# A change to a kernel

A Trainium2 kernel in Tile. Each change is traced through the code before it is run; then its result is given, and at the end why.

## The inputs

From the reference program:

~~~python
D_MODEL = 1024
BATCH = 1
SEQ = 512
DEPTH = 2
A_HEADS = 4
A_KDIM = 128
A_VDIM = 128
A_CHUNK = 64
B_GROUPS = 4
B_GDIM = 128
B_CHUNK = 128
C_QHEADS = 8
C_KVHEADS = 2
C_HDIM = 64
C_WINDOW = 128
C_BLOCK = 128
ROPE_THETA = 500000.0
ROPE_DIM = C_HDIM // 4
N_BRANCH = 3
D_FF = 4 * D_MODEL
EPS = 1e-6
A_KW = A_HEADS * A_KDIM
A_VW = A_HEADS * A_VDIM
B_W = B_GROUPS * B_GDIM
C_QW = C_QHEADS * C_HDIM
C_KVW = C_KVHEADS * C_HDIM
BRANCH_W = A_VW
SPLIT_SIZES = (A_KW, A_VW, A_KW, A_KW, A_VW, B_W, B_W, C_QW, C_KVW, C_KVW, N_BRANCH * D_MODEL)
D_IN = sum(SPLIT_SIZES)
kernel_name = 'hybrid_hgrn2_gmlp_swa_encoder'
_drawn_inputs = setup_inputs
def setup_inputs(seed: int = 0) -> dict:
    key = jax.random.key(seed)
    ks = jax.random.split(key, 14)
    f32 = jnp.float32
    def nrm(k, shape, scale):
        return jax.random.normal(k, shape, f32) * scale
    return {
        'x': nrm(ks[0], (BATCH, SEQ, D_MODEL), 1.0),
        'w_in': nrm(ks[1], (DEPTH, D_MODEL, D_IN), D_MODEL ** -0.5),
        'ln1': 1.0 + nrm(ks[2], (DEPTH, D_MODEL), 0.02),
        'lb_logits': nrm(ks[3], (DEPTH, 2, A_KW), 0.5),
        'a_norm': 1.0 + nrm(ks[4], (DEPTH, A_VDIM), 0.02),
        'w_s': nrm(ks[5], (DEPTH, B_GROUPS, B_CHUNK, B_CHUNK), B_CHUNK ** -0.5),
        'b_s': 1.0 + nrm(ks[6], (DEPTH, B_GROUPS, B_CHUNK), 0.1),
        'sink': nrm(ks[7], (DEPTH, C_QHEADS), 0.5),
        'w_br': nrm(ks[8], (DEPTH, N_BRANCH, BRANCH_W, D_MODEL), BRANCH_W ** -0.5),
        'w_out': nrm(ks[9], (DEPTH, D_MODEL, D_MODEL), D_MODEL ** -0.5),
        'ln2': 1.0 + nrm(ks[10], (DEPTH, D_MODEL), 0.02),
        'w_up': nrm(ks[11], (DEPTH, D_MODEL, D_FF), D_MODEL ** -0.5),
        'w_down': nrm(ks[12], (DEPTH, D_FF, D_MODEL), D_FF ** -0.5),
        'final_norm': 1.0 + nrm(ks[13], (D_MODEL,), 0.02),
    }
def setup_inputs(seed=0):
    import zlib
    import numpy as np
    out = dict(_drawn_inputs(seed))
    spreads = {}
    factors = {}
    for name, (base, spread) in spreads.items():
        noise = np.random.default_rng([zlib.crc32(name.encode()), seed]).standard_normal(out[name].shape)
        drawn = base * np.exp(spread * noise) if base else spread * noise
        out[name] = jnp.asarray(drawn.astype(out[name].dtype))
    for name, factor in factors.items():
        out[name] = (out[name] * factor).astype(out[name].dtype)
    return out
~~~

## The kernel

This version passes the check below.

~~~python
import numpy as np
import concourse.bass as bass
from concourse import mybir
F32 = mybir.dt.float32
F32R = mybir.dt.float32r
U8 = mybir.dt.uint8
AF = mybir.ActivationFunctionType
ALU = mybir.AluOpType
P = 128
S = 512
D = 1024
KT = D // P
DEPTH = 2
NH = 4
EPS = 1e-6
CW = 1024
GA = 0.044715
GC = 0.7978845608028654
NEG = -3.0e38
LEVELS = [1, 2, 4, 8, 16, 32, 64, 128, 256]
A_Q, A_I, A_FF, A_FB, A_G, B_U, B_V = [i * 512 for i in range(7)]
C_Q, C_K, C_V, G_Z = 3584, 4096, 4224, 4352
def ap_of(t, off, dims):
    return bass.AP(tensor=t.tensor, offset=t.offset + off, ap=[t.ap[0]] + dims)
def trunk(tc, xT, ws, vec, bsb, snk, wst, rope, cmask, amask, ident, out):
    nc = tc.nc
    ctr = [0]
    pools = []
    def pool(**kw):
        p = tc.tile_pool(**kw)
        pools.append(p)
        return p.__enter__()
    cst = pool(name="cst", bufs=1)
    sb = pool(name="sb", bufs=1)
    ps = pool(name="ps", bufs=4, space=bass.MemoryType.PSUM)
    dram = pool(name="dram", bufs=1, space=bass.MemoryType.DRAM)
    NT = 50
    def nm(s):
        ctr[0] += 1
        return f"{s}_{ctr[0]}"
    def T(name, dt=F32, w=S, shape=None):
        return sb.tile(shape or [P, w], dt, tag="t", bufs=NT, name=nm(name))
    def Z2(name):
        return sb.tile([P, 2, S], F32, tag="z2", bufs=4, name=nm(name))
    def SM(name, w):
        return sb.tile([P, w], F32, tag="sm", bufs=12, name=nm(name))
    def PM(name="pm"):
        return ps.tile([P, S], F32, tag="m", bufs=3, name=nm(name))
    def PSD(name="pd"):
        return ps.tile([P, S], F32, tag="s", bufs=3, name=nm(name))
    def PSC(name="pc"):
        return ps.tile([P, S], F32, tag="c", bufs=2, name=nm(name))
    def CT(name, w=3 * P):
        return sb.tile([P, 3 * P], F32, tag="ct", bufs=10, name=nm(name))
    hp = tc.high_priority
    cnt = [0]
    def const(src, shape, dt=F32, name=None, eng=None):
        t = cst.tile(shape, dt, name=name)
        (eng or nc.scalar).dma_start(t, src)
        return t
    vec_t = const(vec, [P, 58], name="vec_t")
    id_t = const(ident, [P, P], name="id_t")
    rope_t = const(rope, [P, 2, S], name="rope_t", eng=nc.gpsimd)
    cmask_t = const(cmask, [P, 3 * P], name="cmask_t", eng=nc.gpsimd)
    amask_t = cst.tile([P, 7 * P], U8, name="amask_t")
    for i in range(2):
        w = slice(i * 448, (i + 1) * 448)
        am = T("am")
        nc.gpsimd.dma_start(am[:, 0:448], amask[:, w])
        nc.vector.tensor_copy(amask_t[:, w], am[:, 0:448])
    snk_t = const(bass.AP(tensor=snk.tensor, offset=snk.offset, ap=[[0, P], [1, 16]]), [P, 16], name="snk_t", eng=nc.gpsimd)
    bsb_t = const(bass.AP(tensor=bsb.tensor, offset=bsb.offset, ap=[[0, P], [1, 1024]]), [P, 2, 4, P], name="bsb_t", eng=nc.gpsimd)
    ones_t = cst.tile([P, 1], F32, name="ones_t")
    nc.vector.memset(ones_t, 1.0)
    onep_t = cst.tile([P, 1], F32, name="onep_t")
    nc.vector.memset(onep_t, 1.0)
    mhalf_t = cst.tile([P, 4], F32, name="mhalf_t")
    nc.vector.memset(mhalf_t, -0.5)
    def ln_ap(which, l, kt):
        c = {"ln1": 0, "ln2": 16, "fn": 32}[which] + (l * 8 if which != "fn" else 0) + kt
        return vec_t[:, c:c + 1]
    def anorm_ap(l):
        return vec_t[:, 40 + l:41 + l]
    def wload():
        i = cnt[0]
        cnt[0] += 1
        with hp():
            raw = sb.tile([P, CW], F32, tag="wr", bufs=3, name=nm("wr"))
            nc.sync.dma_start(raw, ws[i])
            hi = sb.tile([P, CW], F32R, tag="wh", bufs=3, name=nm("wh"))
            nc.scalar.copy(hi, raw)
            lo = sb.tile([P, CW], F32R, tag="wl", bufs=3, name=nm("wl"))
            nc.vector.tensor_tensor(lo, raw, hi.bitcast(F32), ALU.subtract)
        return hi, lo
    def mm3(pt, whi, wlo, xhi, xlo, first, last):
        nc.tensor.matmul(pt, whi, xhi, start=first, stop=False)
        nc.tensor.matmul(pt, whi, xlo, start=False, stop=False)
        nc.tensor.matmul(pt, wlo, xhi, start=False, stop=last)
    def proj(xs, name, w=None, koff=0, nk=KT):
        hi, lo = w if w is not None else wload()
        pt = PM(name)
        for k in range(nk):
            c = slice((koff + k) * P, (koff + k + 1) * P)
            mm3(pt, hi[:, c], lo[:, c], xs[k][0], xs[k][1], k == 0, k == nk - 1)
        return pt
    def proj_tok(xs):
        for hf in range(2):
            pts = [PM() for _ in range(2)]
            for j in range(2):
                hi, lo = wload()
                for k4 in range(4):
                    k = 4 * j + k4
                    c = slice(k4 * 256, (k4 + 1) * 256)
                    for t in range(4):
                        tt = slice(t * P, (t + 1) * P)
                        pt = pts[t // 2][:, (t % 2) * 256:(t % 2 + 1) * 256]
                        xh, xl = xs[k][0][:, tt], xs[k][1][:, tt]
                        nc.tensor.matmul(pt, xh, hi[:, c], start=k == 0 and t % 2 == 0, stop=False)
                        nc.tensor.matmul(pt, xl, hi[:, c], start=False, stop=False)
                        nc.tensor.matmul(pt, xh, lo[:, c], start=False, stop=k == 7 and t % 2 == 1)
            for t in range(4):
                yield hf, t, pts[t // 2][:, (t % 2) * 256:(t % 2 + 1) * 256]
    def split(src, hi, lo, scale=None):
        if scale is None:
            nc.scalar.copy(hi, src)
            nc.vector.tensor_tensor(lo, src, hi.bitcast(F32), ALU.subtract)
        else:
            nc.scalar.activation(hi, src, AF.Copy, scale=scale)
            nc.vector.scalar_tensor_tensor(lo, src, scale, hi.bitcast(F32), ALU.mult, ALU.subtract)
    def colsum(acc):
        pt = PSD("cs")
        for j in range(4):
            nc.tensor.matmul(pt[:, j:j + 1], acc[:, j * P:(j + 1) * P], ones_t, start=True, stop=True)
        return pt
    def rstd_c(pt, n):
        t = SM("ms", 4)
        nc.vector.tensor_scalar(t, pt[:, 0:4], 1.0 / n, EPS, ALU.mult, ALU.add)
        r = SM("rs", 4)
        nc.gpsimd.tensor_tensor(r, t, mhalf_t, ALU.pow)
        return r
    def bcast(c):
        pt = PSD("bc")
        for j in range(4):
            nc.tensor.matmul(pt[:, j * P:(j + 1) * P], ap_of(c, j, [[0, P]]), id_t, start=True, stop=True)
        return pt
    class Norm:
        pass
    def norm_begin(which, l):
        n = Norm()
        n.which, n.l, n.acc, n.xs, n.k = which, l, None, [], 0
        return n
    def norm_add(n, xt, do_split=True):
        k = n.k
        n.k += 1
        if do_split:
            hi, lo = T("xh", F32R), T("xl", F32R)
            split(xt, hi, lo, ln_ap(n.which, n.l, k))
            n.xs.append((hi, lo))
        sq = T("sq")
        nc.scalar.activation(sq, xt, AF.Square)
        if n.acc is None:
            n.acc = sq
        else:
            a = T("sqa")
            nc.vector.tensor_tensor(a, n.acc, sq, ALU.add)
            n.acc = a
    def norm_end(n, square=False):
        rc = rstd_c(colsum(n.acc), D)
        n.rc = rc
        src = rc
        if square:
            src = SM("r2", 4)
            nc.vector.tensor_tensor(src, rc, rc, ALU.mult)
        pt = bcast(src)
        n.rb = T("rb")
        nc.scalar.copy(n.rb, pt)
    def lower_bounds():
        a, b = vec_t[:, 42:50], vec_t[:, 50:58]
        V = nc.vector
        m = SM("lb", 8)
        V.tensor_tensor(m, a, b, ALU.max)
        ea, eb = SM("lb", 8), SM("lb", 8)
        V.tensor_tensor(ea, a, m, ALU.subtract)
        V.tensor_tensor(eb, b, m, ALU.subtract)
        nc.scalar.activation(ea, ea, AF.Exp)
        nc.scalar.activation(eb, eb, AF.Exp)
        s = SM("lb", 8)
        V.tensor_tensor(s, ea, eb, ALU.add)
        V.reciprocal(s, s)
        V.tensor_tensor(ea, ea, s, ALU.mult)
        V.tensor_tensor(eb, eb, s, ALU.mult)
        lb = SM("lb", 8)
        V.tensor_tensor(lb, ea, eb, ALU.add)
        V.tensor_tensor(lb, lb, ea, ALU.subtract)
        om = SM("lb", 8)
        V.tensor_scalar(om, lb, -1.0, 1.0, ALU.mult, ALU.add)
        res = []
        for i, src in enumerate((om, lb)):
            g, z = SM("lb", 8), SM("lb", 8)
            V.tensor_scalar(z, src, 0.0, -1.0e30, ALU.is_le, ALU.mult)
            V.tensor_scalar(g, src, 1e-38, None, ALU.max)
            nc.scalar.activation(g, g, AF.Ln)
            r = cst.tile([P, 8], F32, name=f"lbr{i}")
            V.tensor_tensor(r, g, z, ALU.add)
            res.append(r)
        dl = cst.tile([P, 8], F32, name="lbd")
        V.tensor_tensor(dl, res[0], res[1], ALU.subtract)
        return res[0], res[1], dl
    def a_gates(l, h, z2, lbs):
        ex = sb.tile([P, 4, S], F32, tag="ex", bufs=2, name=nm("ex"))
        nc.gpsimd.memset(ex[:, 0], 0.0)
        nc.gpsimd.memset(ex[:, 2], 0.0)
        lfo = [ex[:, 3], ex[:, 1]]
        e = Z2("ga")
        nc.scalar.activation(e, z2, AF.Abs)
        nc.scalar.activation(e, e, AF.Exp, scale=-1.0)
        nc.scalar.activation(e, e, AF.Ln, bias=onep_t[:, 0:1])
        key = Z2("key")
        if l == 0:
            for d in range(2):
                nc.vector.scalar_tensor_tensor(lfo[d], z2[:, d], 0.0, e[:, d], ALU.min, ALU.subtract)
                nc.vector.tensor_tensor(key[:, d], lfo[d], z2[:, d], ALU.subtract)
        else:
            l1p, llb, dl = lbs
            u = e
            nc.vector.scalar_tensor_tensor(u, z2, 0.0, e, ALU.min, ALU.subtract)
            for d in range(2):
                c = slice(d * 4 + h, d * 4 + h + 1)
                nc.vector.scalar_tensor_tensor(key[:, d], u[:, d], l1p[:, c], z2[:, d], ALU.add, ALU.subtract)
                nc.scalar.activation(z2[:, d], u[:, d], AF.Abs, bias=dl[:, c])
                nc.vector.tensor_scalar(u[:, d], u[:, d], l1p[:, c], llb[:, c], ALU.add, ALU.max)
            nc.scalar.activation(z2, z2, AF.Exp, scale=-1.0)
            nc.scalar.activation(z2, z2, AF.Ln, bias=onep_t[:, 0:1])
            for d in range(2):
                nc.vector.tensor_tensor(lfo[d], u[:, d], z2[:, d], ALU.add)
        nc.scalar.activation(key, key, AF.Exp)
        return ex, key
    def a_head(l, h, ex, key, q, vt):
        at = sb.tile([P, 4, S], F32, tag="at", bufs=1, name=nm("at"))
        adiag = ap_of(at, 0, [[5 * P, 4], [1, P]])
        def attn(kk, qq):
            pt = PSD("at")
            for st in range(4):
                c = slice(st * P, (st + 1) * P)
                nc.tensor.matmul(pt[:, c], kk(st), qq[:, c], start=True, stop=True)
            return pt
        def put(pt, mi):
            mk = ap_of(amask_t, mi * P, [[0, 4], [1, P]])
            nc.vector.copy_predicated(adiag, mk, pt.rearrange("p (a b) -> p a b", a=4))
        for li, L in enumerate(LEVELS):
            nb = 256 // L
            shp = "p (b h i) -> p b h i"
            e_k = ap_of(ex, 0, [[2 * L, nb], [2 * S + L, 2], [1, L]])
            e_q = ap_of(ex, S, [[2 * L, nb], [2 * S + L, 2], [1, L]])
            kk = ap_of(key, 0, [[2 * L, nb], [S + L, 2], [1, L]])
            qt = T("qt")
            nc.scalar.activation(qt.rearrange(shp, b=nb, h=2), e_q, AF.Exp)
            nc.vector.tensor_tensor(qt, qt, q, ALU.mult)
            kt_ = T("kt")
            if L == 1:
                nc.vector.tensor_copy(kt_.rearrange(shp, b=nb, h=2), kk)
            else:
                nc.scalar.activation(kt_.rearrange(shp, b=nb, h=2), e_k, AF.Exp)
                k4 = kt_.rearrange(shp, b=nb, h=2)
                nc.vector.tensor_tensor(k4, k4, kk, ALU.mult)
            if L <= 64:
                pt = attn(lambda st: kt_[:, st * P:(st + 1) * P], qt)
                if L == 1:
                    nc.scalar.copy(adiag, pt.rearrange("p (a b) -> p a b", a=4))
                    dg = T("dg")
                    nc.gpsimd.tensor_tensor(dg, key[:, 0], key[:, 1], ALU.add)
                    pt = attn(lambda st: dg[:, st * P:(st + 1) * P], q)
                    put(pt, 0)
                else:
                    put(pt, li)
            elif L == 128:
                pt = PSD("at")
                for st in range(4):
                    o = (st ^ 1) * P
                    nc.tensor.matmul(pt[:, st * P:(st + 1) * P], kt_[:, st * P:(st + 1) * P], qt[:, o:o + P], start=True, stop=True)
                nc.scalar.copy(ap_of(at, P, [[10 * P, 2], [3 * P, 2], [1, P]]), pt.rearrange("p (a b c) -> p a b c", a=2, b=2))
            else:
                for half in range(2):
                    pt = PSD("at")
                    o = (1 - half) * 256
                    for i in range(2):
                        st = half * 2 + i
                        nc.tensor.matmul(pt[:, i * 256:(i + 1) * 256], kt_[:, st * P:(st + 1) * P], qt[:, o:o + 256], start=True, stop=True)
                    nc.scalar.copy(ap_of(at, half * 2 * S + o, [[S, 2], [1, 256]]), pt.rearrange("p (a b) -> p a b", a=2))
            if L < 256:
                d = [[2 * L, nb], [1, L]]
                z = [[2 * L, nb], [0, L]]
                X, R, Y, PP = 0, S, 2 * S, 3 * S
                for o_, i_ in ((X, PP + 2 * L - 1), (PP + L, PP + L - 1), (Y + L, R), (R, R + L)):
                    nc.vector.tensor_tensor(ap_of(ex, o_, d), ap_of(ex, o_, d), ap_of(ex, i_, z), ALU.add)
        po = PSD("av")
        for st in range(4):
            nc.tensor.matmul(po, vt[st][:, h * P:(h + 1) * P], at[:, st], start=st == 0, stop=st == 3)
        o = T("ao")
        nc.scalar.copy(o, po)
        sq = T("asq")
        nc.scalar.activation(sq, po, AF.Square)
        rc = rstd_c(colsum(sq), P)
        rb = bcast(rc)
        on = T("on")
        nc.vector.scalar_tensor_tensor(on, o, anorm_ap(l), rb, ALU.mult, ALU.mult)
        return on
    n1 = norm_begin("ln1", 0)
    for k in range(KT):
        t = T("x")
        nc.scalar.dma_start(t, xT[:, k])
        norm_add(n1, t)
    norm_end(n1)
    lbs = lower_bounds()
    xsrc = xT
    xspill = dram.tile([P, KT, S], F32, name="xspill")
    for l in range(DEPTH):
        xs = n1.xs
        rb, rc = n1.rb, n1.rc
        wst_t = sb.tile([P, 4, P], F32, tag="wst", bufs=1, name=nm("wst"))
        nc.gpsimd.dma_start(wst_t, wst[l])
        def evac(pt, name):
            t = T(name)
            with hp():
                nc.vector.tensor_tensor(t, pt, rb, ALU.mult)
            return t
        def a_ffb(h):
            z2 = Z2("z2")
            for d in range(2):
                pt = proj(xs, f'f{h}')
                with hp():
                    nc.vector.tensor_tensor(z2[:, d], pt, rb, ALU.mult)
            return a_gates(l, h, z2, lbs)
        def tok_tiles(xs, name):
            res = [T(name) for _ in range(4)]
            for hf, t, pt in proj_tok(xs):
                with hp():
                    nc.scalar.activation(res[t][:, hf * 256:(hf + 1) * 256], pt, AF.Copy, scale=rc[:, t:t + 1])
            return res
        def gelu2(z):
            sq = T("gs")
            nc.scalar.activation(sq, z, AF.Square)
            nc.vector.tensor_scalar(sq, sq, GA, 1.0, ALU.mult, ALU.add)
            nc.vector.tensor_tensor(sq, sq, z, ALU.mult)
            nc.scalar.activation(sq, sq, AF.Tanh, scale=GC)
            nc.vector.scalar_tensor_tensor(z, sq, 1.0, z, ALU.add, ALU.mult)
            return z
        oa = []
        g0 = a_ffb(0)
        q0 = evac(proj(xs, "q"), "q")
        vt = tok_tiles(xs, "vt")
        oa.append(a_head(l, 0, *g0, q0, vt))
        g1 = a_ffb(1)
        q1 = evac(proj(xs, "q"), "q")
        def rot(z):
            sh = T("sh")
            nc.vector.stream_shuffle(sh, z, list(range(8, 16)) + list(range(8)) + list(range(16, 32)))
            nc.vector.tensor_tensor(sh, sh, rope_t[:, 1], ALU.mult)
            nc.gpsimd.tensor_tensor(z, z, rope_t[:, 0], ALU.mult)
            nc.vector.tensor_tensor(z, z, sh, ALU.add)
            return z
        cq = [rot(evac(proj(xs, "cq"), "cq")) for _ in range(4)]
        ck = rot(evac(proj(xs, "ck"), "ck"))
        cvT = evac(proj(xs, "cv"), "cv")
        pt = PSD("vT")
        for n in range(4):
            nc.tensor.transpose(pt[:, n * P:(n + 1) * P], cvT[:, n * P:(n + 1) * P], id_t)
        cv = T("cvt")
        nc.scalar.copy(cv, pt)
        oa.append(a_head(l, 1, *g1, q1, vt))
        yc = [(T("ych", F32R), T("ycl", F32R)) for _ in range(4)]
        def c_block(n):
            lo_, hi_ = max(n - 1, 0), min(n + 2, 4)
            nk = (hi_ - lo_) * P
            k0 = lo_ * P
            mo = (lo_ - (n - 1)) * P
            mx = SM("mx", 8)
            sums = SM("su", 8)
            negm = SM("nm", 8)
            po = PSD("pc")
            Ps = []
            for j in range(4):
                for h in range(2):
                    hd = h * 4 + j
                    r = slice(h * 64, h * 64 + 64)
                    pt = PSC("sc")
                    nc.tensor.matmul(pt[:, :nk], cq[j][r, n * P:(n + 1) * P], ck[r, k0:k0 + nk], start=True, stop=True)
                    s = CT("sc")
                    nc.vector.tensor_tensor_reduce(s[:, :nk], pt[:, :nk], cmask_t[:, mo:mo + nk], 0.125, snk_t[:, l * 8 + hd:l * 8 + hd + 1], ALU.add, ALU.max, mx[:, hd:hd + 1])
                    nc.vector.tensor_scalar(negm[:, hd:hd + 1], mx[:, hd:hd + 1], -1.0, None, ALU.mult)
                    nc.scalar.activation(s[:, :nk], s[:, :nk], AF.Exp, bias=negm[:, hd:hd + 1], accum_out=sums[:, hd:hd + 1])
                    Ps.append((hd, j, h, s))
            es = SM("es", 8)
            nc.vector.tensor_tensor(es, snk_t[:, l * 8:l * 8 + 8], negm, ALU.add)
            nc.scalar.activation(es, es, AF.Exp)
            nc.vector.tensor_tensor(es, es, sums, ALU.add)
            nc.vector.reciprocal(es, es)
            for hd, j, h, s in Ps:
                dg = CT("dgr")
                nc.vector.tensor_scalar(dg[:, :P], id_t, es[:, hd:hd + 1], None, ALU.mult)
                pt = PSD("pT")
                for b in range(nk // P):
                    c = slice(b * P, (b + 1) * P)
                    nc.tensor.matmul(pt[:, c], s[:, c], dg[:, :P], start=True, stop=True)
                pT = CT("pT")
                nc.scalar.copy(pT[:, :nk], pt[:, :nk])
                for b in range(nk // P):
                    c = slice(b * P, (b + 1) * P)
                    kb = (lo_ + b) * P
                    nc.tensor.matmul(po[h * 64:h * 64 + 64, j * P:(j + 1) * P], cv[:, kb + h * 64:kb + h * 64 + 64], pT[:, c],
                                     start=b == 0, stop=b == nk // P - 1)
            o = T("co")
            nc.scalar.copy(o, po)
            for j in range(4):
                split(o[:, j * P:(j + 1) * P], yc[j][0][:, n * P:(n + 1) * P], yc[j][1][:, n * P:(n + 1) * P])
        bu = [gelu2(evac(proj(xs, "bu"), "bu")) for _ in range(4)]
        bv = tok_tiles(xs, "bv")
        for t in range(4):
            v = gelu2(bv[t])
            st = SM("bn", 6)
            nc.vector.bn_stats(st, v)
            mv = SM("mv", 2)
            nc.vector.bn_aggr(mv, st)
            rs = SM("lr", 1)
            nc.vector.tensor_scalar(rs, mv[:, 1:2], 4 * EPS, None, ALU.add)
            nc.gpsimd.tensor_tensor(rs, rs, mhalf_t[:, 0:1], ALU.pow)
            nc.vector.tensor_scalar(v, v, mv[:, 0:1], rs[:, 0:1], ALU.subtract, ALU.mult)
        yb = []
        for g in range(4):
            pt = PSD("mx")
            for n in range(4):
                nc.tensor.matmul(pt[:, n * P:(n + 1) * P], bv[n][:, g * P:(g + 1) * P], wst_t[:, g], start=True, stop=True)
            y = T("yb")
            bb = ap_of(bsb_t, (l * 4 + g) * P, [[0, 4], [1, P]])
            nc.vector.tensor_tensor(y.rearrange("p (a b) -> p a b", a=4), pt.rearrange("p (a b) -> p a b", a=4), bb, ALU.add)
            nc.vector.scalar_tensor_tensor(y, y, 0.5, bu[g], ALU.mult, ALU.mult)
            hi, lo = T("ybh", F32R), T("ybl", F32R)
            split(y, hi, lo)
            yb.append((hi, lo))
        for n in range(4):
            c_block(n)
        g2 = a_ffb(2)
        q2 = evac(proj(xs, "q"), "q")
        oa.append(a_head(l, 2, *g2, q2, vt))
        g3 = a_ffb(3)
        q3 = evac(proj(xs, "q"), "q")
        oa.append(a_head(l, 3, *g3, q3, vt))
        sg = []
        for h in range(4):
            z = evac(proj(xs, "ag"), "ag")
            th = T("th")
            nc.scalar.activation(th, z, AF.Tanh, scale=0.5)
            nc.vector.scalar_tensor_tensor(z, th, 1.0, z, ALU.add, ALU.mult)
            sg.append(z)
        ya = []
        for h in range(4):
            y = oa[h]
            nc.vector.scalar_tensor_tensor(y, y, 0.5, sg[h], ALU.mult, ALU.mult)
            hi, lo = T("yah", F32R), T("yal", F32R)
            split(y, hi, lo)
            ya.append((hi, lo))
        mg = [None] * KT
        ms = [None] * KT
        for bi, ybr in enumerate((yb, yc, ya)):
            wbr = None
            for d in range(KT):
                zp = proj(xs, f'gz{bi}{d}')
                z = T("gz")
                with hp():
                    nc.vector.tensor_tensor(z, zp, rb, ALU.mult)
                    nc.scalar.activation(z, z, AF.Tanh, scale=0.5)
                if d % 2 == 0:
                    wbr = wload()
                yp = proj(ybr, f'y{bi}{d}', w=wbr, koff=(d % 2) * 4, nk=4)
                with hp():
                    if bi == 0:
                        mg[d] = T("mg")
                        nc.vector.scalar_tensor_tensor(mg[d], z, 1.0, yp, ALU.add, ALU.mult)
                    else:
                        nc.vector.scalar_tensor_tensor(z, z, 1.0, yp, ALU.add, ALU.mult)
                        nc.vector.tensor_tensor(mg[d], mg[d], z, ALU.add)
                    if bi == 2:
                        hi, lo = T("mgh", F32R), T("mgl", F32R)
                        split(mg[d], hi, lo)
                        ms[d] = (hi, lo)
        n2 = norm_begin("ln2", l)
        xcur = []
        for d in range(KT):
            xr = T("x")
            nc.gpsimd.dma_start(xr, xsrc[:, d])
            xcur.append(xr)
            pt = proj(ms, 'wo')
            with hp():
                nc.vector.scalar_tensor_tensor(xcur[d], pt, 0.5, xcur[d], ALU.mult, ALU.add)
                norm_add(n2, xcur[d])
        with hp():
            norm_end(n2, square=True)
        acc = [None] * KT
        n1 = norm_begin("ln1" if l + 1 < DEPTH else "fn", l + 1)
        for qd in range(4):
            hs = []
            for f in range(8):
                pt = proj(n2.xs, f'up{qd}{f}')
                u = T("u")
                with hp():
                    nc.scalar.activation(u, pt, AF.Relu)
                    nc.vector.tensor_tensor(u, u, u, ALU.mult)
                    hi, lo = T("hh", F32R), T("hl", F32R)
                    split(u, hi, lo)
                hs.append((hi, lo))
            for d in range(KT):
                pt = proj(hs, f'dn{qd}{d}')
                with hp():
                    if qd == 0:
                        acc[d] = T("acc")
                        nc.scalar.copy(acc[d], pt)
                    else:
                        nc.vector.tensor_tensor(acc[d], pt, acc[d], ALU.add)
                    if qd == 3:
                        nc.vector.tensor_tensor(acc[d], acc[d], n2.rb, ALU.mult)
                        nc.vector.tensor_tensor(xcur[d], xcur[d], acc[d], ALU.add)
                        norm_add(n1, xcur[d], do_split=l + 1 < DEPTH)
                        if l + 1 < DEPTH:
                            nc.gpsimd.dma_start(xspill[:, d], xcur[d])
        with hp():
            norm_end(n1)
        xsrc = xspill
    for k in range(KT):
        o = T("fo")
        nc.vector.scalar_tensor_tensor(o, xcur[k], ln_ap("fn", 0, k), n1.rb, ALU.mult, ALU.mult)
        nc.sync.dma_start(out[:, k], o)
    for p in reversed(pools):
        p.__exit__(None, None, None)
def _order_layer(w_in, w_br, w_out, w_up, w_down):
    res = []
    def tproj(w, cols):
        res.append(w[:, cols].reshape(KT, P, P).transpose(1, 0, 2).reshape(P, CW))
    def tok(w, c0):
        for hf in range(2):
            c = c0 + hf * 256
            for j in range(2):
                res.append(w[j * 512:(j + 1) * 512, c:c + 256].reshape(4, P, 256).transpose(1, 0, 2).reshape(P, CW))
    def col(base, i):
        return slice(base + i * P, base + (i + 1) * P)
    def head(h):
        for base in (A_FF, A_FB, A_Q):
            tproj(w_in, col(base, h))
    qcols = [np.concatenate([np.arange(C_Q + j * 64, C_Q + j * 64 + 64), np.arange(C_Q + (4 + j) * 64, C_Q + (4 + j) * 64 + 64)]) for j in range(4)]
    head(0)
    tok(w_in, A_I)
    head(1)
    for j in range(4):
        tproj(w_in, qcols[j])
    tproj(w_in, col(C_K, 0))
    tproj(w_in, col(C_V, 0))
    for i in range(4):
        tproj(w_in, col(B_U, i))
    tok(w_in, B_V)
    head(2)
    head(3)
    for i in range(4):
        tproj(w_in, col(A_G, i))
    crows = np.concatenate([q - C_Q for q in qcols])
    for br in (1, 2, 0):
        wb = w_br[br][crows] if br == 2 else w_br[br]
        for d in range(KT):
            tproj(w_in, col(G_Z + br * D, d))
            if d % 2 == 0:
                res.append(wb[:, d * P:(d + 2) * P].reshape(4, P, 2, P).transpose(1, 2, 0, 3).reshape(P, CW))
    for d in range(KT):
        tproj(w_out, col(0, d))
    for qd in range(4):
        for f in range(8):
            tproj(w_up, col(qd * D, f))
        for d in range(KT):
            tproj(w_down[qd * D:(qd + 1) * D], col(0, d))
    return res
def _host(x, w_in, ln1, lb_logits, a_norm, w_s, b_s, sink, w_br, w_out, ln2, w_up, w_down, final_norm):
    a = {}
    a["xT"] = np.ascontiguousarray(x[0].T.reshape(KT, P, S).transpose(1, 0, 2))
    chunks = []
    for l in range(DEPTH):
        chunks += _order_layer(w_in[l], w_br[l], w_out[l], w_up[l], w_down[l])
    a["ws"] = np.stack(chunks)
    a["vec"] = np.concatenate([
        ln1.reshape(16, P).T, ln2.reshape(16, P).T, final_norm.reshape(8, P).T, a_norm.reshape(2, P).T,
        lb_logits.reshape(16, P).T], axis=1)
    a["bsb"] = np.ascontiguousarray(b_s.reshape(1, 1024))
    a["snk"] = np.ascontiguousarray(sink.reshape(1, 16))
    a["wst"] = np.ascontiguousarray(w_s.transpose(0, 3, 1, 2))
    f = np.float32
    inv = np.power(f(500000.0), -np.arange(8, dtype=f) * f(2.0 / 16)).astype(f)
    ang = (np.arange(S, dtype=f)[:, None] * inv[None, :]).astype(f)
    cos, sin = np.cos(ang).astype(f).T, np.sin(ang).astype(f).T
    rope = np.zeros((P, 2, S), f)
    rope[:, 0] = 1.0
    for b in (0, 64):
        rope[b:b + 8, 0] = cos
        rope[b + 8:b + 16, 0] = cos
        rope[b:b + 8, 1] = -sin
        rope[b + 8:b + 16, 1] = sin
    a["rope"] = rope
    i, j = np.arange(P)[:, None], np.arange(P)[None, :]
    cm = np.zeros((P, 3 * P), f)
    cm[:, :P] = np.where(j >= i, 0.0, NEG)
    cm[:, 2 * P:] = np.where(j <= i, 0.0, NEG)
    a["cmask"] = cm
    am = [i == j]
    for L in LEVELS[1:7]:
        am.append((i // (2 * L) == j // (2 * L)) & (i // L != j // L))
    a["amask"] = np.concatenate(am, axis=1).astype(f)
    a["ident"] = np.eye(P, dtype=f)
    return a
_NAMES = ["xT", "ws", "vec", "bsb", "snk", "wst", "rope", "cmask", "amask", "ident"]
def kernel(**inputs):
    import concourse.bacc as _bacc
    import concourse.tile as _tile
    from concourse.bass_utils import run_bass_kernel_spmd as _run
    nc = _bacc.Bacc("TRN2", target_bir_lowering=False, num_devices=1)
    host = _host(**{k: np.asarray(v) for k, v in inputs.items()})
    arrays, args = {}, []
    for name in _NAMES:
        v = np.ascontiguousarray(host[name])
        arrays[f"in_{name}_dram"] = v
        args.append(nc.dram_tensor(f"in_{name}_dram", v.shape, mybir.dt.from_np(v.dtype), kind="ExternalInput").ap())
    args.append(nc.dram_tensor("out_0_dram", (P, KT, S), F32, kind="ExternalOutput").ap())
    with _tile.TileContext(nc) as tc:
        trunk(tc, *args)
    r = _run(nc, [arrays], core_ids=[0])
    o = np.asarray(r.results[0]["out_0_dram"])
    return np.ascontiguousarray(o.transpose(1, 0, 2).reshape(D, S).T)[None]
~~~

## The check

Each version is built for the chip and then run in the instruction-level simulator with its race detector on. The run must end, and the outputs must be finite and agree with the reference within bounds. A version can fail by a data race, a semaphore race, a deadlock, NaN or inf, wrong values, a read of memory that it has not written, or a refusal by the build. The simulator fills memory that was never written with NaN and refuses most reads of bytes that still belong to an earlier tile. Tile gives a tile its slot at its first write; tiles of one tag take their slots in the order in which the code first writes them, while other ready work may be reordered; a deadlock over slots is found when the kernel is built. The race detector takes semaphore waits and drains, with what follows from them, as order. Queue order serves between TensorE's matmuls and transposes, except in the row-tile case below; on another engine it does not order a compute instruction's write after an earlier compute instruction's read, whatever the distance. It also counts as data races, when nothing orders them, two engines on one PSUM bank and 32-partition quadrant, reads included; two matmuls from different row tiles of one tiling mode into one bank and quadrant; and two Pool instructions in which different Q7 cores both read or both write the same 16 partitions, the cores being counted from each operand's start partition. A wait on an engine's compute instruction covers its earlier compute instructions. Most reads of SBUF or PSUM bytes last written under another tensor's name are refused, padding included.

## Change 1, to the kernel above

~~~diff
--- before.py
+++ after.py
@@ -34,7 +34,8 @@
     sb = pool(name="sb", bufs=1)
     ps = pool(name="ps", bufs=4, space=bass.MemoryType.PSUM)
     dram = pool(name="dram", bufs=1, space=bass.MemoryType.DRAM)
-    NT = 50
+    NT = 44
+    WB = 2
     def nm(s):
         ctr[0] += 1
         return f"{s}_{ctr[0]}"
@@ -50,8 +51,10 @@
         return ps.tile([P, S], F32, tag="s", bufs=3, name=nm(name))
     def PSC(name="pc"):
         return ps.tile([P, S], F32, tag="c", bufs=2, name=nm(name))
-    def CT(name, w=3 * P):
-        return sb.tile([P, 3 * P], F32, tag="ct", bufs=10, name=nm(name))
+    def CT(name):
+        return sb.tile([P, 3 * P], F32, tag="ct", bufs=8, name=nm(name))
+    def YR(name):
+        return sb.tile([P, S], F32R, tag="yr", bufs=10, name=nm(name))
     hp = tc.high_priority
     cnt = [0]
     def const(src, shape, dt=F32, name=None, eng=None):
@@ -87,9 +90,9 @@
         with hp():
             raw = sb.tile([P, CW], F32, tag="wr", bufs=3, name=nm("wr"))
             nc.sync.dma_start(raw, ws[i])
-            hi = sb.tile([P, CW], F32R, tag="wh", bufs=3, name=nm("wh"))
+            hi = sb.tile([P, CW], F32R, tag="wh", bufs=WB, name=nm("wh"))
             nc.scalar.copy(hi, raw)
-            lo = sb.tile([P, CW], F32R, tag="wl", bufs=3, name=nm("wl"))
+            lo = sb.tile([P, CW], F32R, tag="wl", bufs=WB, name=nm("wl"))
             nc.vector.tensor_tensor(lo, raw, hi.bitcast(F32), ALU.subtract)
         return hi, lo
     def mm3(pt, whi, wlo, xhi, xlo, first, last):
@@ -352,67 +355,6 @@
         oa.append(a_head(l, 0, *g0, q0, vt))
         g1 = a_ffb(1)
         q1 = evac(proj(xs, "q"), "q")
-        def rot(z):
-            sh = T("sh")
-            nc.vector.stream_shuffle(sh, z, list(range(8, 16)) + list(range(8)) + list(range(16, 32)))
-            nc.vector.tensor_tensor(sh, sh, rope_t[:, 1], ALU.mult)
-            nc.gpsimd.tensor_tensor(z, z, rope_t[:, 0], ALU.mult)
-            nc.vector.tensor_tensor(z, z, sh, ALU.add)
-            return z
-        cq = [rot(evac(proj(xs, "cq"), "cq")) for _ in range(4)]
-        ck = rot(evac(proj(xs, "ck"), "ck"))
-        cvT = evac(proj(xs, "cv"), "cv")
-        pt = PSD("vT")
-        for n in range(4):
-            nc.tensor.transpose(pt[:, n * P:(n + 1) * P], cvT[:, n * P:(n + 1) * P], id_t)
-        cv = T("cvt")
-        nc.scalar.copy(cv, pt)
-        oa.append(a_head(l, 1, *g1, q1, vt))
-        yc = [(T("ych", F32R), T("ycl", F32R)) for _ in range(4)]
-        def c_block(n):
-            lo_, hi_ = max(n - 1, 0), min(n + 2, 4)
-            nk = (hi_ - lo_) * P
-            k0 = lo_ * P
-            mo = (lo_ - (n - 1)) * P
-            mx = SM("mx", 8)
-            sums = SM("su", 8)
-            negm = SM("nm", 8)
-            po = PSD("pc")
-            Ps = []
-            for j in range(4):
-                for h in range(2):
-                    hd = h * 4 + j
-                    r = slice(h * 64, h * 64 + 64)
-                    pt = PSC("sc")
-                    nc.tensor.matmul(pt[:, :nk], cq[j][r, n * P:(n + 1) * P], ck[r, k0:k0 + nk], start=True, stop=True)
-                    s = CT("sc")
-                    nc.vector.tensor_tensor_reduce(s[:, :nk], pt[:, :nk], cmask_t[:, mo:mo + nk], 0.125, snk_t[:, l * 8 + hd:l * 8 + hd + 1], ALU.add, ALU.max, mx[:, hd:hd + 1])
-                    nc.vector.tensor_scalar(negm[:, hd:hd + 1], mx[:, hd:hd + 1], -1.0, None, ALU.mult)
-                    nc.scalar.activation(s[:, :nk], s[:, :nk], AF.Exp, bias=negm[:, hd:hd + 1], accum_out=sums[:, hd:hd + 1])
-                    Ps.append((hd, j, h, s))
-            es = SM("es", 8)
-            nc.vector.tensor_tensor(es, snk_t[:, l * 8:l * 8 + 8], negm, ALU.add)
-            nc.scalar.activation(es, es, AF.Exp)
-            nc.vector.tensor_tensor(es, es, sums, ALU.add)
-            nc.vector.reciprocal(es, es)
-            for hd, j, h, s in Ps:
-                dg = CT("dgr")
-                nc.vector.tensor_scalar(dg[:, :P], id_t, es[:, hd:hd + 1], None, ALU.mult)
-                pt = PSD("pT")
-                for b in range(nk // P):
-                    c = slice(b * P, (b + 1) * P)
-                    nc.tensor.matmul(pt[:, c], s[:, c], dg[:, :P], start=True, stop=True)
-                pT = CT("pT")
-                nc.scalar.copy(pT[:, :nk], pt[:, :nk])
-                for b in range(nk // P):
-                    c = slice(b * P, (b + 1) * P)
-                    kb = (lo_ + b) * P
-                    nc.tensor.matmul(po[h * 64:h * 64 + 64, j * P:(j + 1) * P], cv[:, kb + h * 64:kb + h * 64 + 64], pT[:, c],
-                                     start=b == 0, stop=b == nk // P - 1)
-            o = T("co")
-            nc.scalar.copy(o, po)
-            for j in range(4):
-                split(o[:, j * P:(j + 1) * P], yc[j][0][:, n * P:(n + 1) * P], yc[j][1][:, n * P:(n + 1) * P])
         bu = [gelu2(evac(proj(xs, "bu"), "bu")) for _ in range(4)]
         bv = tok_tiles(xs, "bv")
         for t in range(4):
@@ -434,34 +376,85 @@
             bb = ap_of(bsb_t, (l * 4 + g) * P, [[0, 4], [1, P]])
             nc.vector.tensor_tensor(y.rearrange("p (a b) -> p a b", a=4), pt.rearrange("p (a b) -> p a b", a=4), bb, ALU.add)
             nc.vector.scalar_tensor_tensor(y, y, 0.5, bu[g], ALU.mult, ALU.mult)
-            hi, lo = T("ybh", F32R), T("ybl", F32R)
-            split(y, hi, lo)
-            yb.append((hi, lo))
+            yb.append(y)
+        oa.append(a_head(l, 1, *g1, q1, vt))
+        def rot(z):
+            sh = T("sh")
+            nc.vector.stream_shuffle(sh, z, list(range(8, 16)) + list(range(8)) + list(range(16, 32)))
+            nc.vector.tensor_tensor(sh, sh, rope_t[:, 1], ALU.mult)
+            nc.gpsimd.tensor_tensor(z, z, rope_t[:, 0], ALU.mult)
+            nc.vector.tensor_tensor(z, z, sh, ALU.add)
+            return z
+        cq = [rot(evac(proj(xs, "cq"), "cq")) for _ in range(4)]
+        ck = rot(evac(proj(xs, "ck"), "ck"))
+        cvT = evac(proj(xs, "cv"), "cv")
+        pt = PSD("vT")
+        for n in range(4):
+            nc.tensor.transpose(pt[:, n * P:(n + 1) * P], cvT[:, n * P:(n + 1) * P], id_t)
+        cv = T("cvt")
+        nc.scalar.copy(cv, pt)
+        yc_n = []
+        def c_block(n):
+            lo_, hi_ = max(n - 1, 0), min(n + 2, 4)
+            nb = hi_ - lo_
+            nk = nb * P
+            k0 = lo_ * P
+            mo = (lo_ - (n - 1)) * P
+            po = PSD("pc")
+            for j in range(4):
+                mx, sums, es = SM("mx", 2), SM("su", 2), SM("es", 2)
+                Ps = []
+                for h in range(2):
+                    hd = j * 2 + h
+                    r = slice(h * 64, h * 64 + 64)
+                    pt = PSC("sc")
+                    nc.tensor.matmul(pt[:, :nk], cq[j][r, n * P:(n + 1) * P], ck[r, k0:k0 + nk], start=True, stop=True)
+                    s = CT("sc")
+                    nc.vector.tensor_tensor_reduce(s[:, :nk], pt[:, :nk], cmask_t[:, mo:mo + nk], 0.125, snk_t[:, l * 8 + hd:l * 8 + hd + 1], ALU.add, ALU.max, mx[:, h:h + 1])
+                    Ps.append(s)
+                nc.vector.tensor_scalar(mx, mx, -1.0, None, ALU.mult)
+                for h in range(2):
+                    nc.scalar.activation(Ps[h][:, :nk], Ps[h][:, :nk], AF.Exp, bias=mx[:, h:h + 1], accum_out=sums[:, h:h + 1])
+                nc.vector.tensor_tensor(es, snk_t[:, l * 8 + 2 * j:l * 8 + 2 * j + 2], mx, ALU.add)
+                nc.scalar.activation(es, es, AF.Exp)
+                nc.vector.tensor_tensor(es, es, sums, ALU.add)
+                nc.vector.reciprocal(es, es)
+                for h in range(2):
+                    dg = sb.tile([P, P], F32, tag="dgr", bufs=4, name=nm("dgr"))
+                    nc.vector.tensor_scalar(dg, id_t, es[:, h:h + 1], None, ALU.mult)
+                    pt = PSC("pT")
+                    for b in range(nb):
+                        c = slice(b * P, (b + 1) * P)
+                        nc.tensor.matmul(pt[:, c], Ps[h][:, c], dg, start=True, stop=True)
+                    pT = CT("pT")
+                    nc.scalar.copy(pT[:, :nk], pt[:, :nk])
+                    for b in range(nb):
+                        c = slice(b * P, (b + 1) * P)
+                        kb = (lo_ + b) * P
+                        nc.tensor.matmul(po[h * 64:h * 64 + 64, j * P:(j + 1) * P], cv[:, kb + h * 64:kb + h * 64 + 64], pT[:, c],
+                                         start=b == 0, stop=b == nb - 1)
+            o = T("co")
+            nc.scalar.copy(o, po)
+            yc_n.append(o)
         for n in range(4):
             c_block(n)
         g2 = a_ffb(2)
         q2 = evac(proj(xs, "q"), "q")
         oa.append(a_head(l, 2, *g2, q2, vt))
-        g3 = a_ffb(3)
-        q3 = evac(proj(xs, "q"), "q")
-        oa.append(a_head(l, 3, *g3, q3, vt))
-        sg = []
-        for h in range(4):
-            z = evac(proj(xs, "ag"), "ag")
-            th = T("th")
-            nc.scalar.activation(th, z, AF.Tanh, scale=0.5)
-            nc.vector.scalar_tensor_tensor(z, th, 1.0, z, ALU.add, ALU.mult)
-            sg.append(z)
-        ya = []
-        for h in range(4):
-            y = oa[h]
-            nc.vector.scalar_tensor_tensor(y, y, 0.5, sg[h], ALU.mult, ALU.mult)
-            hi, lo = T("yah", F32R), T("yal", F32R)
-            split(y, hi, lo)
-            ya.append((hi, lo))
         mg = [None] * KT
         ms = [None] * KT
-        for bi, ybr in enumerate((yb, yc, ya)):
+        def merge_pass(bi, ys):
+            ybr = []
+            for y in ys:
+                hi, lo = YR("yh"), YR("yl")
+                with hp():
+                    if isinstance(y, list):
+                        for n, t in enumerate(y):
+                            c = slice(n * P, (n + 1) * P)
+                            split(t, hi[:, c], lo[:, c])
+                    else:
+                        split(y, hi, lo)
+                ybr.append((hi, lo))
             wbr = None
             for d in range(KT):
                 zp = proj(xs, f'gz{bi}{d}')
@@ -483,6 +476,21 @@
                         hi, lo = T("mgh", F32R), T("mgl", F32R)
                         split(mg[d], hi, lo)
                         ms[d] = (hi, lo)
+        merge_pass(0, yb)
+        g3 = a_ffb(3)
+        q3 = evac(proj(xs, "q"), "q")
+        oa.append(a_head(l, 3, *g3, q3, vt))
+        sg = []
+        for h in range(4):
+            z = evac(proj(xs, "ag"), "ag")
+            th = T("th")
+            nc.scalar.activation(th, z, AF.Tanh, scale=0.5)
+            nc.vector.scalar_tensor_tensor(z, th, 1.0, z, ALU.add, ALU.mult)
+            sg.append(z)
+        merge_pass(1, [[t[:, j * P:(j + 1) * P] for t in yc_n] for j in range(4)])
+        for h in range(4):
+            nc.vector.scalar_tensor_tensor(oa[h], oa[h], 0.5, sg[h], ALU.mult, ALU.mult)
+        merge_pass(2, oa)
         n2 = norm_begin("ln2", l)
         xcur = []
         for d in range(KT):
@@ -546,27 +554,30 @@
         for base in (A_FF, A_FB, A_Q):
             tproj(w_in, col(base, h))
     qcols = [np.concatenate([np.arange(C_Q + j * 64, C_Q + j * 64 + 64), np.arange(C_Q + (4 + j) * 64, C_Q + (4 + j) * 64 + 64)]) for j in range(4)]
-    head(0)
-    tok(w_in, A_I)
-    head(1)
-    for j in range(4):
-        tproj(w_in, qcols[j])
-    tproj(w_in, col(C_K, 0))
-    tproj(w_in, col(C_V, 0))
-    for i in range(4):
-        tproj(w_in, col(B_U, i))
-    tok(w_in, B_V)
-    head(2)
-    head(3)
-    for i in range(4):
-        tproj(w_in, col(A_G, i))
     crows = np.concatenate([q - C_Q for q in qcols])
-    for br in (1, 2, 0):
+    def merge(br):
         wb = w_br[br][crows] if br == 2 else w_br[br]
         for d in range(KT):
             tproj(w_in, col(G_Z + br * D, d))
             if d % 2 == 0:
                 res.append(wb[:, d * P:(d + 2) * P].reshape(4, P, 2, P).transpose(1, 2, 0, 3).reshape(P, CW))
+    head(0)
+    tok(w_in, A_I)
+    head(1)
+    for i in range(4):
+        tproj(w_in, col(B_U, i))
+    tok(w_in, B_V)
+    for j in range(4):
+        tproj(w_in, qcols[j])
+    tproj(w_in, col(C_K, 0))
+    tproj(w_in, col(C_V, 0))
+    head(2)
+    merge(1)
+    head(3)
+    for i in range(4):
+        tproj(w_in, col(A_G, i))
+    merge(2)
+    merge(0)
     for d in range(KT):
         tproj(w_out, col(0, d))
     for qd in range(4):
@@ -586,7 +597,7 @@
         ln1.reshape(16, P).T, ln2.reshape(16, P).T, final_norm.reshape(8, P).T, a_norm.reshape(2, P).T,
         lb_logits.reshape(16, P).T], axis=1)
     a["bsb"] = np.ascontiguousarray(b_s.reshape(1, 1024))
-    a["snk"] = np.ascontiguousarray(sink.reshape(1, 16))
+    a["snk"] = np.ascontiguousarray(sink.reshape(2, 2, 4).transpose(0, 2, 1).reshape(1, 16))
     a["wst"] = np.ascontiguousarray(w_s.transpose(0, 3, 1, 2))
     f = np.float32
     inv = np.power(f(500000.0), -np.arange(8, dtype=f) * f(2.0 / 16)).astype(f)
~~~

### Trace

1. The hunks in order:
   - `NT = 50` becomes 44 and `WB = 2` appears. Tag `t` loses six [P, 512] slots.
   - `CT` goes from 10 to 8 slots. New tag `yr` has 10 F32R slots of [P, S].
   - `wload`: tags `wh` and `wl` go from 3 to 2 slots; `wr` stays at 3.
   - The attention branch moves after the `bu`/`bv`/`yb` block, and `a_head(l, 1, ...)` sits between them.
   - `yb` keeps plain `y` tiles; its split moves into `merge_pass`.
   - `c_block` works per head pair. Statistics are 2 wide, `dgr` has its own tag (4 slots), the transposes use `PSC`, and the outputs are kept in `yc_n`.
   - The merge loop becomes `merge_pass(bi, ys)`, called after heads 2 and 3.
   - Host: weight chunk order, and sink order.

2. Space per partition. Tag `t` falls by 6 × 2 KiB = 12, `ct` by 2 × 1.5 = 3, and `wh` plus `wl` by 2 × 4 = 8. `yr` adds 10 × 2 = 20 and `dgr` adds 4 × 0.5 = 2. The net is about 1 KiB less, so space closes.

3. Is the weight stream still matched?
   - Kernel order: f, f, q of head 0; `vt` (4 chunks); head 1; four `bu`; `bv` (4); four `cq`, `ck`, `cv`; head 2; merge 0 on `yb`; head 3; four `ag`; merge 1 on C; merge 2 on A.
   - Host order: `head(0)`, `tok(A_I)`, `head(1)`, B_U, `tok(B_V)`, `qcols`, C_K, C_V, `head(2)`, `merge(1)`, `head(3)`, A_G, `merge(2)`, `merge(0)`. Equal, chunk for chunk.
   - `a_head` loads no weight, so moving it shifts nothing.

4. Is the sink order right? `hd = j * 2 + h` must name original head h·4 + j. `sink.reshape(2, 2, 4).transpose(0, 2, 1)` puts [l, h, j] at l·8 + 2j + h. The pair slice `l * 8 + 2 * j : +2` matches as well. Closed.

5. Can two `wh` slots stall the merge? At d = 0 the gate chunk takes one slot and `wbr` the other. At d = 1 the gate chunk reuses the first, freed by the d = 0 gate matmuls, and `yp` reads `wbr`. At d = 2 the gate slot is free, and `wbr` is released once d = 1's `yp` is done. At most two are live, so this closes.

6. `c_block` slots:
   - Each pair takes two `sc` and two `pT` tiles of `ct`: 4 of 8.
   - `PSC` holds two scores, freed by `tensor_tensor_reduce`, then `pT` banks one after another.
   - `po` holds one of three `s` banks.
   - `sm` has three tiles per pair against 12.
   - `mx` is written in both columns before the in-place negate. `sums` is written by both `accum_out` writes before `es` reads it.
   - The new operands have the same engines and memories as those they replace. Nothing fails here.

7. `yr`: each pass writes 4 × 2 = 8 tiles in all four column blocks and reads them through d = 7. The next pass needs 8 of 10 slots and waits for matmuls that do not depend on it. Closed.

8. Does 44 hold for tag `t` through the branch phase? Live tiles, in code order:
   - `xs` 16 and `rb` 1: 17. `vt` brings 21, `oa[0]` 22, `q1` 23.
   - `bu` 4 and `bv` 4: 31. The `yb` tiles replace `bu`, and `bv` goes: 27 with `q1`.
   - After head 1: 17 + 4 `vt` + 2 `oa` + 4 `yb` = 27.
   - `cq` 4, `ck`, `cv`: 33. Four `co`: 37. After the blocks: 31.
   - Head 2: 32. Merge 0 frees `yb` and adds 8 `mg`: 36, plus `z`.
   - `q3` makes 37, and `a_head`'s `qt`, `kt`, `dg` make 40.
   - After `vt` goes, 33; `sg` 4 makes 37.
   - Merge 2 reaches about 36 while `mgh`/`mgl` replace `mg`.
   
   This phase fits in 44.

9. The output projection: `ms` 16 stay live to the last `wo`. At d = 6 there are 7 `xcur`, 14 `n2.xs`, and the old sum, `sq` and `sqa`: 16 + 7 + 14 + 3 = 40. At d = 7, before the matmuls free `ms`: 16 + 8 + 14 + 1 = 39. It fits.

10. The feed-forward block is untouched by the diff but draws from the same tag.
    - `n2.xs` is 16 tiles, read by `proj(n2.xs, f'up{qd}{f}')` up to qd = 3.
    - `n2.rb` is one tile, read only at qd = 3.
    - `xcur` is 8 tiles, read at qd = 3.
    - Together: 25.
    - For qd = 0, `hs` gains `T("hh")` and `T("hl")` for f = 0..7. At f = 7 the count is 25 + 14 + `u`, `hh`, `hl` = 42. After `u` goes, it is 41.

11. The `dn` loop at qd = 0: `acc[d] = T("acc")`, written by `nc.scalar.copy(acc[d], pt)`.
    - d = 0 gives 42, d = 1 gives 43, d = 2 gives 44. Every slot is taken.
    - d = 3 needs a 45th. Which of the 44 could be released first?
    - `n2.xs`: needed by the ups of qd = 1, whose `u` tiles come after `acc[3]` in tag order.
    - `n2.rb`, `xcur` and `acc[0..2]`: read again at qd = 3 or qd = 1.
    - `hs`: each `proj(hs, ...)` reads all 8 pairs, and the last read is d = 7.

12. Could the d = 7 matmuls run ahead and free `hs`? `PM` has `bufs=3`. The d = 3 result keeps its bank until the copy into `acc[3]`, which lacks a slot. d = 4 and d = 5 take the other two banks, and their `acc` tiles come later in tag order. d = 6 finds no `m` bank, so d = 7 never issues. `hs` is never released and `acc[3]` never gets its slot: a cycle.

13. Cross-check with the old constant: at qd = 1, f = 7, the count is 25 + 8 `acc` + 14 + 3 = 50, exactly the old `NT`. The count therefore agrees with the passing code, and 44 falls short by six.

14. Forecast: the branch rewrite, chunk order and sink order hold up, and the smaller pools are sufficient in the branches. The feed-forward block needs 49 live tiles in tag `t` at qd = 0 and 50 at qd = 1, with 44 provided. The wait cycle at `acc[3]` of layer 0 holds on any schedule and should surface as a slot deadlock while the kernel is built, before any simulation.

Verdict before the run: it deadlocks (chance of passing: 3 in 100).

### Result

The version deadlocked.

~~~text
DeadlockException: Deadlock detected!
Tile ex_1811_9337 (needed by I-9338, InstMemset from kernel.py::214) is waiting for a slot of tag 'ex' of pool 'sb' (bufs=2); all of that tag's slots are held by ex_1358_7193, ex_1434_7718.
Tile acc_1027_5210 (needed by I-5211, InstTensorCopy from kernel.py::524) is waiting for a slot of tag 't' of pool 'sb' (bufs=44); all of that tag's slots are held by acc_1012_5111, acc_1017_5144, acc_1022_5177, hh_1006_5076, hh_957_4810, hh_964_4848, hh_971_4886, hh_978_4924, hh_985_4962, hh_992_5000, hh_999_5038, hl_1000_5039, hl_1007_5077, hl_958_4811, hl_965_4849, hl_972_4887, hl_979_4925, hl_986_4963, hl_993_5001, rb_951_4774, x_875_4424, x_883_4464, x_892_4506, x_901_4548, x_910_4590, x_919_4632, x_928_4674, x_937_4716, xh_880_4458, xh_888_4498, xh_897_4540, xh_906_4582, xh_915_4624, xh_ [cut]
Tile dn06_1041_5284 (needed by I-5285, InstMatmult from kernel.py::99) is waiting for a slot of tag 'm' of pool 'ps' (bufs=3); all of that tag's slots are held by dn03_1026_5185, dn04_1031_5218, dn05_1036_5251.
Tile wh_1049_5346 (needed by I-5347, InstTensorCopy from kernel.py::94) is waiting for a slot of tag 'wh' of pool 'sb' (bufs=2); all of that tag's slots are held by wh_1039_5280, wh_1044_5313.
Tile wr_1069_5458 (needed by I-5459, InstDMACopy from kernel.py::92) is waiting for a slot of tag 'wr' of pool 'sb' (bufs=3); all of that tag's slots are held by wr_1048_5344, wr_1055_5382, wr_1062_5420.
If the tiles on a line above must be live at the same time, raise bufs= for their tag or give some of them another tag.
  line 638, in kernel: with _tile.TileContext(nc) as tc:
~~~

## Why change 1 failed

Another version passed the same check. Against the failing version:

~~~diff
--- before.py
+++ after.py
@@ -494,7 +494,9 @@
         n2 = norm_begin("ln2", l)
         xcur = []
         for d in range(KT):
-            xr = T("x")
+            if d % 2 == 0:
+                x2 = Z2("x")
+            xr = x2[:, d % 2]
             nc.gpsimd.dma_start(xr, xsrc[:, d])
             xcur.append(xr)
             pt = proj(ms, 'wo')
@@ -520,7 +522,9 @@
                 pt = proj(hs, f'dn{qd}{d}')
                 with hp():
                     if qd == 0:
-                        acc[d] = T("acc")
+                        if d % 4 == 0:
+                            a4 = sb.tile([P, 4, S], F32, tag="ex", bufs=2, name=nm("acc"))
+                        acc[d] = a4[:, d % 4]
                         nc.scalar.copy(acc[d], pt)
                     else:
                         nc.vector.tensor_tensor(acc[d], pt, acc[d], ALU.add)
~~~

The trunk's tag `t` was cut by `NT = 44`, but the feed-forward block still keeps too many of its tiles live. When layer 0's `dn` loop at qd = 0 starts, `n2.xs` holds 16, `n2.rb` 1, `xcur` 8 and `hs` 16: 41. `acc[d] = T("acc")` takes three more, which fills 44. The fourth, `acc_1027_5210`, must wait.

None of those 44 can go. `n2.xs` is read by later `up` projections, `xcur`, `rb` and `acc` are read later, and `hs` is read by every `dn` projection up to d = 7. With `PM` at three banks, `dn03`, `dn04` and `dn05` hold tag `m` until their copies into `acc`, so `dn06` cannot start and `hs` is never released. The `wh`, `wr` and `ex` lines are likely the stall spreading.

The rule comes from the code and the message: a slot is freed only after its tile's last access. The old `NT = 50` covered the peak exactly: 25 + 8 `acc` + 14 + 3 at qd = 1, f = 7.

The repair cures it. `x2 = Z2("x")` and `a4` in tag `ex` move 16 tiles out of `t`, leaving 34 at that point. Either move alone counts 42 there (not run).

On a chip. The build stops while the instructions are being ordered, so no program exists and nothing reaches a chip.

The trace in hindsight. Steps 10 to 12 decided it, with 41 tiles before the loop and the bank cycle at `acc[3]`; the message lists three `acc` tiles and `dn03` to `dn05` as predicted. Step 13's 50 recounts correctly.

Step 14 is false in "needs 49 live tiles in tag `t` at qd = 0". By step 12's own bank count, five `acc` copies let `dn07` issue and free `hs`, so 25 + 16 + 5 = 46 are forced; 44 is still too few.

The other version's pass supports steps 3 and 4 on chunk and sink order and step 6 on `c_block`, which that diff leaves alone.

To carry over. When a tag's slot count is cut, recount its live tiles in every later phase that draws on the same tag, including loops the diff leaves untouched, and check whether the PSUM banks let the last reader run ahead.
